# A change to a kernel

A Trainium2 kernel in raw Bass. Each change is traced through the code before it is run; then its result is given, and at the end why.

## The inputs

From the reference program:

~~~python
D_MODEL = 1024
BATCH = 1
SEQ = 256
DEPTH = 2
CHUNK = 64
N_A_LAYERS = DEPTH // 2
N_B_LAYERS = DEPTH - N_A_LAYERS
N_DENSE_LAYERS = (DEPTH + 1) // 2
N_MOE_LAYERS = DEPTH // 2
A_QK_DIM = 64
A_V_DIM = 2 * A_QK_DIM
A_HEADS = D_MODEL // (2 * A_QK_DIM)
A_QK_WIDTH = A_HEADS * 2 * A_QK_DIM
A_V_WIDTH = A_HEADS * A_V_DIM
B_HEAD_DIM = 64
B_Q_HEADS = D_MODEL // B_HEAD_DIM
B_KV_HEADS = 4
B_GROUP = B_Q_HEADS // B_KV_HEADS
WINDOW = 128
WINDOW_CHUNKS = WINDOW // CHUNK
BAND = WINDOW_CHUNKS * CHUNK
N_BUCKETS = 32
MAX_DISTANCE = 128
N_BIAS_HEADS = B_Q_HEADS
D_FF = 2816
N_EXPERTS = 8
TOP_K = 2
D_EXPERT = 3584
Q_BLOCK = 128
MOE_BLOCK = 256
ADA_SCALE = 0.5
EPS = 1e-6
NEG_INF = -1e30
kernel_name = "yoco_diffattn_swa_sink_moe_encoder"
_drawn_inputs = setup_inputs
def setup_inputs(seed: int = 0) -> dict:
    key = jax.random.key(seed)
    ks = iter(jax.random.split(key, 40))
    D = D_MODEL
    def w(shape, fan_in, scale=1.0):
        return jax.random.normal(next(ks), shape, jnp.float32) * (scale * fan_in ** -0.5)
    def gain(shape):
        return 1.0 + 0.05 * jax.random.normal(next(ks), shape, jnp.float32)
    def small(shape, s):
        return s * jax.random.normal(next(ks), shape, jnp.float32)
    return {
        "x": jax.random.normal(next(ks), (BATCH, SEQ, D), jnp.float32),
        "c": jax.random.normal(next(ks), (BATCH, D), jnp.float32),
        "ada_w": w((DEPTH, D, 6 * D), D, ADA_SCALE),
        "ada_b": small((DEPTH, 6 * D), 0.02),
        "norm_attn": gain((DEPTH, D)),
        "norm_ffn": gain((DEPTH, D)),
        "rel_bias": small((N_BUCKETS, N_BIAS_HEADS), 0.5),
        "a_w_qkv": w((N_A_LAYERS, D, 2 * A_QK_WIDTH + A_V_WIDTH), D),
        "a_q_norm": gain((N_A_LAYERS, A_QK_DIM)),
        "a_k_norm": gain((N_A_LAYERS, A_QK_DIM)),
        "a_lambda": small((N_A_LAYERS, 4, A_QK_DIM), 0.1),
        "a_subln": gain((N_A_LAYERS, A_V_DIM)),
        "a_w_o": w((N_A_LAYERS, A_V_WIDTH, D), A_V_WIDTH),
        "kv_ada_w": w((D, 2 * D), D, ADA_SCALE),
        "kv_ada_b": small((2 * D,), 0.02),
        "kv_norm": gain((D,)),
        "kv_w": w((D, 2 * B_KV_HEADS * B_HEAD_DIM), D),
        "kv_k_norm": gain((B_HEAD_DIM,)),
        "b_w_q": w((N_B_LAYERS, D, B_Q_HEADS * B_HEAD_DIM), D),
        "b_q_norm": gain((N_B_LAYERS, B_HEAD_DIM)),
        "b_sinks": small((N_B_LAYERS, B_Q_HEADS), 0.5),
        "b_w_o": w((N_B_LAYERS, B_Q_HEADS * B_HEAD_DIM, D), B_Q_HEADS * B_HEAD_DIM),
        "ffn_w_in": w((N_DENSE_LAYERS, D, 2 * D_FF), D),
        "ffn_w_out": w((N_DENSE_LAYERS, D_FF, D), D_FF),
        "moe_router_w": w((N_MOE_LAYERS, D, N_EXPERTS), D),
        "moe_router_b": small((N_MOE_LAYERS, N_EXPERTS), 0.01),
        "moe_w_in": w((N_MOE_LAYERS, N_EXPERTS, D, 2 * D_EXPERT), D),
        "moe_w_out": w((N_MOE_LAYERS, N_EXPERTS, D_EXPERT, D), D_EXPERT),
    }
def setup_inputs(seed=0):
    import zlib
    import numpy as np
    out = dict(_drawn_inputs(seed))
    spreads = {}
    factors = {'norm_attn': 3.619,
     'a_q_norm': 5.012,
     'a_k_norm': 6.124,
     'a_subln': 2.823,
     'kv_ada_b': 4.77,
     'kv_norm': 3.817,
     'kv_k_norm': 7.118,
     'b_q_norm': 8.0,
     'b_sinks': 8.0,
     'moe_router_b': 13.69}
    for name, (base, spread) in spreads.items():
        noise = np.random.default_rng([zlib.crc32(name.encode()), seed]).standard_normal(out[name].shape)
        drawn = base * np.exp(spread * noise) if base else spread * noise
        out[name] = __import__('jax').numpy.asarray(drawn.astype(out[name].dtype))
    for name, factor in factors.items():
        out[name] = (out[name] * factor).astype(out[name].dtype)
    return out
~~~

## The kernel

This version passes the check below. Parts that the changes do not touch are left out, as marked.

~~~python
import math
from contextlib import ExitStack
from itertools import islice
import concourse.bass as bass
import numpy as np
from concourse import mybir
ALU = mybir.AluOpType
ACT = mybir.ActivationFunctionType
AX = mybir.AxisListType.X
F32 = mybir.dt.float32
F32R = mybir.dt.float32r
I32 = mybir.dt.int32
P = 128
D = 1024
# ... lines 15 to 20 left out
HEADS = 8
NBIAS = 16
# ... lines 23 to 33 left out
S_BUFS = 4
# ... lines 35 to 59 left out
S_SPARE = {"A": 5, "B": 0}
# ... lines 61 to 63 left out
def ring(unit):
    return unit + sum(KT for first, _ in RING_ADA if unit >= first)
# ... lines 66 to 82 left out
        self.engine, self.sem, self.n, self.base = engine, sem, 0, None
# ... lines 84 to 87 left out
def trunk(nc, t):
    ctx = ExitStack()
    with ctx:
# ... lines 91 to 99 left out
        X = sb("X", [P, TB, D])
        H = sb("H", [P, TB, D])
        HT_HI = sb("HT_HI", [P, KT, TB * P], F32R)
        HT_LO = sb("HT_LO", [P, KT, TB * P], F32R)
        Q = sb("Q", [P, TB, D])
# ... lines 105 to 107 left out
        S = sb("S", [P, 2, 2, 256])
# ... lines 109 to 113 left out
        sinks = sb("sinks", [P, NBIAS])
# ... lines 115 to 120 left out
        sm = sb("sm", [P, S_BUFS, 16])
        neglam = sb("neglam", [P, 4])
# ... lines 123 to 129 left out
        PS = ctx.enter_context(nc.psum_tensor("PS", [P, 8, 512], F32))
# ... lines 131 to 144 left out
        def s_buf(a, n):
            if n % S_BUFS < 2:
                return S[:, n % S_BUFS, :, :]
            return MOD[:, S_SPARE[a], :].rearrange("p (n m k) -> p n m k", n=2, m=2)[:, n % 2, :, :]
        def toep_rows(h):
            j = h % TOEP_SLOTS
            place = (Q if j < TOEP_SLOTS // 2 else K)[:, :, :].rearrange("p i n -> p (i n)")
            j %= TOEP_SLOTS // 2
            return place[:, j * SPAN:(j + 1) * SPAN]
        FSIL = Q[:, 0, 0:512].rearrange("p (i f) -> p i f", i=TB)
        FACT = Q[:, 0, 512:1024].rearrange("p (i f) -> p i f", i=TB)
# ... lines 156 to 165 left out
        XT_HI = HT_HI[:, 0:4, :].rearrange("p a (b s) -> p (a b) s", b=2)
# ... lines 167 to 210 left out
        for a in "AB":
            attn[a] = {n: sem(f"{n}_{a}") for n in (
                "logits", "biased", "negmax", "expd", "probs", "pt_psum", "pt_ready", "pv", "o_ready")}
# ... lines 214 to 264 left out
        def _(sp):
            with nc.allow_non_contiguous_dma(reason="short rows of c"):
# ... lines 267 to 366 left out
        def _(pool):
# ... lines 368 to 375 left out
            for rows in (MOD[:, 2:5, :], MOD[:, 6, :]):
                pool.memset(rows, 0.0).then_inc(mod_cleared, 1)
# ... lines 378 to 395 left out
            pool.wait_ge(attn["A"]["pt_psum"], TB * HEADS)
            pool.dma_start(GB, t["norm_ffn"][0:1, :].partition_broadcast(P)).then_inc(gain_landed, 16)
            pool.wait_ge(h_ready, 2 * TB)
            for rows in (MOD[:, 0:2, :], MOD[:, 5, :], MOD[:, 7:9, :]):
                pool.memset(rows, 0.0).then_inc(mod_cleared, 1)
# ... lines 401 to 422 left out
            pool.wait_ge(attn["B"]["pt_psum"], TB * HEADS)
            pool.dma_start(GB, t["norm_ffn"][1:2, :].partition_broadcast(P)).then_inc(gain_landed, 16)
            def gathered(dst, rows, index, landed):
                pool.indirect_dma_start(dst, None, rows.ap(), bass.IndirectOffsetOnAxis(ap=index, axis=0)
# ... lines 427 to 452 left out
        @block.scalar
        def _(act):
            chain = Chain(act, x_squares)
            def pair(b):
                return PS[:, b:b + 2, :].rearrange("p b n -> p (b n)")
            def hi(u, *units):
                for k in units:
                    act.wait_ge(w_landed[u.raw(k)], u.landed(k))
                    if u.first + k >= SPLIT_SLOTS:
                        act.wait_ge(w_used, u.count(k - SPLIT_SLOTS) + 1)
                    nc.scalar.activation(WHI[:, u.split(k), :], WRAW[:, u.raw(k), :], ACT.Copy
                                         ).then_inc(w_hi, 1)
            def hi_ff_in(u, units, turn, s0=False):
                first_step = [Units(U_FF).raw(k) for k in range(FF_IN)]
                for k in units:
                    r = u.raw(k)
                    act.wait_ge(w_landed_b[r], 16 if s0 else turn * 16 + (32 if r in first_step else 16))
                    hi(u, k)
            def squares(src, i):
                chain(nc.scalar.activation(W4[:, :], src, ACT.Square, accum_out=nx[:, i, 0:1]))
            tables = [0]
            def load_table(func):
                n = tables[0]
                tables[0] += 1
                nc.scalar.activation(rt[:, 7, n:n + 1], ones[:, 0:1], func)
            roots = [0]
            def root(ap):
                roots[0] += 1
                act.wait_ge(var_ready, roots[0])
                nc.scalar.activation(ap, ap, ACT.Sqrt).then_inc(root_ready, 1)
            def norm_root():
                for i in range(TB):
                    squares(X[:, i, :], i)
                root(nx[:, :, 1:2])
            def mod_rows(slot, bank, halves_before):
                act.wait_ge(mod_sum, halves_before + 2)
                nc.scalar.activation(MOD[:, slot, :], pair(bank), ACT.Copy).then_inc(mod_ready, 2)
            def ada_row(g, bank):
                act.wait_ge(ada_pe, (g + 1) * KT)
                nc.scalar.activation(MOD[:, LATE_SLOTS[RING_ADA[g][1]], :], pair(bank), ACT.Copy
                                     ).then_inc(mod_ready, 2)
            def ht_his(use, scale=None):
                for b in range(4):
                    act.wait_ge(ht_psum, 4 * use + b + 1)
                    nc.scalar.activation(
                        HT_HI[:, 2 * b:2 * b + 2, :].rearrange("p k s -> p (k s)"), PS[:, b, :], ACT.Copy,
                        **({} if scale is None else dict(scale=scale))).then_inc(ht_hi, 1)
            def transposed(first, dst_of, col, banks, total):
                for n, bank in enumerate(banks):
                    act.wait_ge(total, first + n + 1)
                    nc.scalar.activation(dst_of(n), PS[:, bank, :], ACT.Copy, scale=gcol[:, col:col + 1]
                                         ).then_inc(qkt_ready if total is qkt_psum else kbt_ready, 1)
            def attention(a):
                sems = attn[a]
                def exps(n):
                    i, span = n // HEADS, (n // HEADS + 1) * P
                    act.wait_ge(sems["negmax"], n + 1)
                    buf, c = s_buf(a, n), sm[:, n % S_BUFS, :]
                    for m in range(2):
# ... lines 512 to 518 stand in the diff
                def copy_pt(n):
                    maps = 1 if a == "A" else 2
                    span = (n // HEADS + 1) * P
                    act.wait_ge(sems["pt_psum"], n + 1)
                    if n >= 2:
                        act.wait_ge(sems["pv"], n - 1)
                    nc.scalar.activation(PT[:, n % 2, 0:maps, 0:span],
                                         PS[:, 4 + n % 2, :].rearrange("p (m k) -> p m k", m=2)[:, 0:maps, 0:span],
                                         ACT.Copy).then_inc(sems["pt_ready"], 1)
# ... lines 528 to 535 stand in the diff
                exps(0)
                exps(1)
                for n in range(n_all):
# ... lines 539 to 548 stand in the diff
            nc.scalar.activation(condT[:, :], condT[:, :], ACT.Silu).then_inc(cond_ready, 1)
            small = [
                (gcol[0:64, 0:1], t["a_q_norm"].rearrange("l d -> d l")),
                (gcol[64:128, 0:1], t["a_q_norm"].rearrange("l d -> d l")),
                (gcol[0:64, 1:2], t["a_k_norm"].rearrange("l d -> d l")),
                (gcol[64:128, 1:2], t["a_k_norm"].rearrange("l d -> d l")),
                (gcol[:, 2:3], t["a_subln"].rearrange("l d -> d l")),
                (gcol[0:64, 3:4], t["b_q_norm"].rearrange("l d -> d l")),
                (gcol[64:128, 3:4], t["b_q_norm"].rearrange("l d -> d l")),
                (gcol[0:64, 4:5], t["kv_k_norm"].rearrange("(d o) -> d o", o=1)),
                (gcol[64:128, 4:5], t["kv_k_norm"].rearrange("(d o) -> d o", o=1)),
                (lamv, t["a_lambda"].rearrange("l a d -> l (a d)").partition_broadcast(P)),
                (sinks[:, :], t["b_sinks"].partition_broadcast(P)),
                (rb[:, :], t["moe_router_b"].partition_broadcast(P)),
                (wr[:, :].rearrange("p (k e) -> p k e", k=KT),
                 t["moe_router_w"].rearrange("l (k p) e -> p (l k) e", p=P)),
            ]
            assert len(small) == SMALL
            for dst, src in small:
                with nc.allow_non_contiguous_dma(reason="short columns of gains"):
                    act.dma_start(dst, src).then_inc(small_landed, 16)
            act.dma_start(GB, t["norm_attn"][0:1, :].partition_broadcast(P)).then_inc(gain_first, 16)
            for h in range(NBIAS):
                act.wait_ge(toep_mm, h + 1)
                if h >= TOEP_SLOTS:
                    act.wait_ge(toep_dram[h % TOEP_SLOTS], 16)
                nc.scalar.activation(toep_rows(h), PS[:, 4 + h % 4, 0:SPAN], ACT.Copy).then_inc(toep_sbuf, 1)
                act.wait_ge(toep_sbuf, h + 1)
                act.dma_start(TOEP.ap()[h], toep_rows(h)).then_inc(toep_dram[h % TOEP_SLOTS], 16)
            act.wait_ge(x_landed, 16)
            act.wait_ge(sq_read, 1)
            nc.scalar.activation(neglam[:, 0:2], neglam[:, 0:2], ACT.Exp).then_inc(sq_ready, 1)
            act.wait_ge(cst_landed, 16)
            load_table(ACT.Sqrt)
            norm_root()
            ht_his(0)
            u = Units(U_QKV)
            def block_squares(banks_of, width, count, heads):
                for i in range(TB):
                    act.wait_ge(sq_read, count + i)
                    nc.scalar.activation(W4[:, 0:width], banks_of(i), ACT.Square).then_inc(sq_ready, 1)
                    root(ss[:, i, 0:heads])
            hi(u, *range(0, 14))
            act.wait_ge(w_used, U_QKV + KT)
            block_squares(lambda i: pair(4 + 2 * i), D, 1, 16)
            hi(u, *range(14, 20))
            act.wait_ge(w_used, U_QKV + 2 * KT)
            block_squares(lambda i: pair(2 * i), D, 3, 16)
            hi(u, *range(20, 24))
            transposed(0, lambda n: Q[:, n // 2, (n % 2) * 512:(n % 2) * 512 + 512], 0, range(0, 4), qkt_psum)
            hi(u, 24, 25)
            transposed(4, lambda n: K[:, n // 2, (n % 2) * 512:(n % 2) * 512 + 512], 1, range(0, 4), qkt_psum)
            hi(u, 26, 27)
            load_table(ACT.Exp)
            act.wait_ge(w_used, U_WO)
            for i in range(TB):
                nc.scalar.activation(V[:, i, :], pair(4 + 2 * i), ACT.Copy).then_inc(v_copied, 1)
            attention("A")
            act.wait_ge(attn["A"]["o_ready"], TB * HEADS)
            block_squares(lambda i: Q[:, i, :], D, 5, 8)
            mod_rows(MOD0[2], 4, 4)
            mod_rows(MOD0[3], 6, 6)
            ht_his(1, scale=gcol[:, 2:3])
# ... lines 612 to 620 left out
            def f_at(n):
                act.wait_ge(at_psum, n)
                nc.scalar.activation(AT_HI[:, :], PS[:, 2, :], ACT.Copy).then_inc(at_hi, 1)
            def mod_half(chunk, half):
                act.wait_ge(mod_sum, 2 * (ADA_EARLY + chunk) + 1 + half)
                row = MOD[:, LATE_SLOTS[chunk], half * 512:half * 512 + 512]
                nc.scalar.activation(row, PS[:, 3, :], ACT.Copy).then_inc(mod_ready, 1)
# ... lines 628 to 654 left out
            for i in range(TB):
                nc.scalar.activation(KV[:, i, 256:512], PS[:, 4 + i, 256:512], ACT.Copy)
# ... lines 657 to 665 left out
            transposed(8, lambda n: Q[:, n // 2, (n % 2) * 512:(n % 2) * 512 + 512], 3, range(0, 4), qkt_psum)
            attention("B")
            ht_his(5)
            hi(u, *range(13, 20))
            nc.scalar.activation(wr_hi[:, :], wr[:, :], ACT.Copy).then_inc(wr_hi_ready, 1)
# ... lines 671 to 677 left out
            nc.scalar.activation(by_expert, PS[0:N_EXP, 4, 0:TB * P], ACT.Copy).then_inc(r_sbuf, 1)
# ... lines 679 to 681 left out
            def moe(p):
                steps0 = MOE_STEPS * p
                def xt(e, last=None):
# ... lines 685 to 687 left out
                    nc.scalar.activation(XT_HI.rearrange("p k s -> p (k s)"), pair(5), ACT.Copy
# ... lines 689 to 692 left out
                def at(s):
                    act.wait_ge(e_at_psum, s + (steps0 + 1))
                    nc.scalar.activation(AT_HI[:, :], PS[:, 2, :], ACT.Copy).then_inc(e_at_hi, 1)
# ... lines 696 to 722 left out
        def _(dve):
            chain = Chain(dve, dve_chain)
            V_ = nc.vector
            def bc(ap, n):
                return ap.unsqueeze(2).broadcast_to([ap.shape[0], ap.shape[1], n])
# ... lines 728 to 732 left out
            def products(n0, row, ks):
                for k in ks:
                    dve.wait_ge(ada_landed[k % ADA_SLOTS], n0 * (16 // ADA_SLOTS) + 16 * (k // ADA_SLOTS + 1))
                    if k or not isinstance(n0, int) or n0:
                        dve.wait_ge(ada_used, n0 + k)
                    V_.scalar_tensor_tensor(row, ADA[:, k % ADA_SLOTS, :], condT[:, k:k + 1], row,
                                            ALU.mult, ALU.add).then_inc(ada_used, 1)
            roots = [0]
            def await_root():
                roots[0] += 1
                dve.wait_ge(root_ready, roots[0])
            def rms(squares):
                dve.wait_ge(x_squares, squares)
                V_.tensor_scalar(nx[:, :, 1:2], nx[:, :, 0:1], 1.0 / D, EPS, ALU.mult, ALU.add
                                 ).then_inc(var_ready, 1)
                await_root()
                chain(V_.reciprocal(nx[:, :, 1:2], nx[:, :, 1:2]))
            def fold(scale_slot, scale, gains):
                if gains == 1:
                    dve.wait_ge(gain_first, 16)
                else:
                    dve.wait_ge(gain_landed, 16 * (gains - 1))
                V_.scalar_tensor_tensor(MOD[:, scale_slot, :], scale, 1.0, GB,
                                        ALU.add, ALU.mult).then_inc(gain_used, 1)
            def norm(scale_slot, shift, gains):
                dve.wait_ge(gain_used, gains)
                for i in range(TB):
                    chain(V_.scalar_tensor_tensor(H[:, i, :], X[:, i, :], nx[:, i, 1:2], MOD[:, scale_slot, :],
                                                  ALU.mult, ALU.mult))
                    V_.tensor_tensor(H[:, i, :], H[:, i, :], shift, ALU.add
                                     ).then_inc(h_ready, 1)
            def ht_los(use, scale=None):
                for b in range(4):
                    dve.wait_ge(ht_hi, 4 * use + b + 1)
                    dst = HT_LO[:, 2 * b:2 * b + 2, :].rearrange("p k s -> p (k s)")
                    high = f32(HT_HI[:, 2 * b:2 * b + 2, :].rearrange("p k s -> p (k s)"))
                    if scale is None:
                        V_.tensor_tensor(dst, PS[:, b, :], high, ALU.subtract).then_inc(ht_lo, 1)
                    else:
                        V_.scalar_tensor_tensor(dst, PS[:, b, :], scale, high, ALU.mult, ALU.subtract
                                                ).then_inc(ht_lo, 1)
            def head_norm(count, heads, width, src_of, dst_of, done, squares_wide=None):
                for i in range(TB):
                    dve.wait_ge(sq_ready, count + i + 1)
                    chain(V_.tensor_reduce(ss[:, i, 0:heads],
                                           W4[:, 0:heads * width].rearrange("p (h d) -> p h d", h=heads),
                                           axis=AX, op=ALU.add))
                    V_.tensor_scalar(ss[:, i, 0:heads], ss[:, i, 0:heads], 1.0 / width, EPS,
                                     ALU.mult, ALU.add).then_inc(var_ready, 1)
                    await_root()
                    V_.reciprocal(ss[:, i, 0:heads], ss[:, i, 0:heads]).then_inc(sq_read, 1)
                    dve.wait_ge(sq_read, count + i + 1)
                    for dst in dst_of(i):
                        last = V_.tensor_tensor(dst, src_of(i), bc(ss[:, i, 0:heads], width), ALU.mult)
                        last.then_inc(done, 1)
            def attention(a):
                sems = attn[a]
                def biased(n):
                    i, h = n // HEADS, n % HEADS
                    span = (i + 1) * P
# ... lines 793 to 809 stand in the diff
                    buf = s_buf(a, n)
# ... lines 811 to 832 stand in the diff
                    V_.tensor_tensor(X[:, i, :], X[:, i, :], tmp_of(i), ALU.add).then_inc(x_new, 1)
            def pair(b):
                return PS[:, b:b + 2, :].rearrange("p b n -> p (b n)")
            V_.memset(MOD[:, 0:2, :], 0.0).then_inc(mod_clear, 1)
            dve.wait_ge(mod_clear, 1)
            dve.wait_ge(modb_first, 16)
            dve.wait_ge(cond_ready, 1)
            products(0, MOD[:, MOD0[0], :], range(KT))
            dve.wait_ge(small_landed, 16 * SMALL)
            lv = lamv.rearrange("p (a b d) -> p a b d", a=2, b=2)
            chain(V_.tensor_tensor(lv[:, :, 0, :], lv[:, :, 0, :], lv[:, :, 1, :], ALU.mult))
            V_.tensor_reduce(neglam[:, 0:2], lv[:, :, 0, :], axis=AX, op=ALU.add).then_inc(sq_read, 1)
            products(KT, MOD[:, MOD0[1], :], range(0, 4))
# ... lines 846 to 851 stand in the diff
            products(KT, MOD[:, MOD0[1], :], range(4, 6))
            rms(2)
            products(KT, MOD[:, MOD0[1], :], range(6, 8))
            dve.wait_ge(mod_sum, 4)
            fold(MOD0[1], pair(6), 1)
            norm(MOD0[1], pair(4), 1)
            ht_los(0)
            u = Units(U_QKV)
            dve.wait_ge(modb_landed, 32)
            rest = iter([(c, k) for c in range(2, ADA_EARLY) for k in range(KT)])
            def lo_and_products(k, n):
                lo(u, k)
                for _ in range(n):
                    c, kt = next(rest)
                    products(c * KT, MOD[:, MOD0[c], :], (kt,))
            for k in range(0, 14):
                lo_and_products(k, 0 if k < 4 else 1)
            for j in range(TOEP_SLOTS):
                dve.wait_ge(toep_dram[j], 16 * (NBIAS // TOEP_SLOTS + (j < NBIAS % TOEP_SLOTS)))
            def heads_of(ap, h):
                return ap.rearrange("p (h d) -> p h d", h=h)
            head_norm(1, 16, 64, lambda i: heads_of(pair(4 + 2 * i), 16),
                      lambda i: [heads_of(Q[:, i, :], 16)], qk_norm)
            for k in range(14, 20):
                lo_and_products(k, 1)
            head_norm(3, 16, 64, lambda i: heads_of(pair(2 * i), 16),
                      lambda i: [heads_of(K[:, i, :], 16)], qk_norm)
            for k in range(20, 24):
                lo_and_products(k, 2)
            assert next(rest, None) is None
            lo(u, *range(24, 28))
            dve.wait_ge(bias_landed, 16)
            dve.wait_ge(bias_masked, 1)
            attention("A")
            dve.wait_ge(attn["A"]["o_ready"], TB * HEADS)
            head_norm(5, 8, P, lambda i: heads_of(Q[:, i, :], 8), lambda i: [heads_of(Q[:, i, :], 8)], h_ready)
            ht_los(1, scale=gcol[:, 2:3])
            lo(u, *range(28, 36))
            dve.wait_ge(w_used, U_FF)
            dve.wait_ge(mod_ready, 4)
            residual(lambda i: pair(4 + 2 * i), MOD0[2], lambda i: H[:, i, :])
            dve.wait_ge(mod_sum, 10)
            fold(MOD0[4], pair(0), 2)
            rms(4)
            norm(MOD0[4], MOD[:, MOD0[3], :], 2)
            ht_los(2)
            def f_act(n):
                dve.wait_ge(silu_ready, n)
                V_.tensor_tensor(FACT, FSIL, PS[:, 0:2, FC:2 * FC], ALU.mult).then_inc(act_ready, 1)
            def f_at(n):
                dve.wait_ge(at_hi, n)
                V_.tensor_tensor(AT_LO[:, :], PS[:, 2, :], f32(AT_HI[:, :]), ALU.subtract).then_inc(at_ready, 1)
            f_act(1)
            dve.wait_ge(modb_landed, 64)
            first = U_FF + FF_IN
            late = iter([divmod(n, KT) for n in range((LATE_SHIFT_F + 1) * KT)])
            def late_products(n):
                for c, k in islice(late, n):
                    products((ADA_EARLY + c) * KT, MOD[:, LATE_SLOTS[c], :], (k,))
# ... lines 911 to 940 left out
            head_norm(9, 16, 64, lambda i: heads_of(pair(4 + 2 * i), 16),
                      lambda i: [heads_of(Q[:, i, :], 16)], qk_norm)
            dve.wait_ge(bias_masked, 4)
            attention("B")
# ... lines 945 to 960 left out
            chain(V_.tensor_tensor(W4[:, 256:384], ident, iota, ALU.mult))
            chain(V_.tensor_reduce(tokid[:, 0:1], W4[:, 256:384], axis=AX, op=ALU.add))
# ... lines 963 to 973 left out
            chain(V_.tensor_tensor(equal, equal, lower, ALU.mult))
            chain(V_.tensor_tensor(above, above, equal, ALU.add))
            chain(V_.tensor_reduce(rank, above, axis=AX, op=ALU.add))
            V_.tensor_scalar(mask, rank, 1.5, None, ALU.is_lt).then_inc(mask_ready, 1)
            chain(V_.tensor_reduce(small[:, 0:2], logits, axis=AX, op=ALU.max))
            V_.tensor_tensor(ex, logits, bc(small[:, 0:2], N_EXP), ALU.subtract).then_inc(r_shift, 1)
            dve.wait_ge(r_exp, 1)
            dve.wait_ge(mask_ready, 1)
            chain(V_.tensor_tensor(ex, ex, mask, ALU.mult))
            chain(V_.tensor_reduce(small[:, 2:4], ex, axis=AX, op=ALU.add))
            chain(V_.reciprocal(small[:, 4:6], small[:, 2:4]))
            chain(V_.tensor_tensor(wt, ex, bc(small[:, 4:6], N_EXP), ALU.mult))
            dve.wait_ge(pos_psum, 1)
            chain(V_.tensor_copy(rt[:, 5, :], PS[:, 6, 0:16]))
            chain(V_.tensor_reduce(small[0:1, 6:7], PS[0:1, 6, 16:24], axis=AX, op=ALU.max))
            V_.tensor_scalar(flag[:, :], small[0:1, 6:7], float(P), None, ALU.is_gt).then_inc(flag_ready, 1)
            def moe(p):
# ... lines 991 to 994 left out
                for e in range(N_EXP):
                    for i in range(TB):
                        V_.tensor_scalar(SEL[:, e, i, :], iota, pos[:, i, e:e + 1], mask[:, i, e:e + 1],
                                         ALU.is_equal, ALU.mult).then_inc(sel_ready, 1)
                def rows():
# ... lines 1000 to 1004 left out
                    chain(V_.scalar_tensor_tensor(at3, first_row, float(TB * P), pos, ALU.mult, ALU.add))
                    for k in range(2):
                        chain(V_.tensor_scalar(chosen, rank2, float(k), None, ALU.is_equal))
                        chain(V_.tensor_tensor(part, chosen, at, ALU.mult))
                        chain(V_.tensor_reduce(small[:, 8 + 2 * k:10 + 2 * k], part3, axis=AX, op=ALU.add))
                        chain(V_.tensor_tensor(part, chosen, wt2, ALU.mult))
                        chain(V_.tensor_reduce(small[:, 12 + 2 * k:14 + 2 * k], part3, axis=AX, op=ALU.add))
# ... lines 1012 to 1025 left out
                def y(e, last):
# ... lines 1027 to 1029 left out
                    V_.tensor_tensor(Y, pair(3), MOD[:, MOD1[5], :], ALU.mult).then_inc(ey_ready, 1)
# ... lines 1031 to 1034 left out
                def act(s):
                    dve.wait_ge(e_silu, s + (steps0 + 1))
                    V_.tensor_tensor(EACT, ESIL, PS[:, 1, :], ALU.mult).then_inc(e_act, 1)
# ... lines 1038 to 1067 left out
                if not p:
                    rows()
# ... lines 1070 to 1078 left out
                y(e, base + (MOE_STEPS - 1) * E_UNITS + E_OUT)
            over = overflow_flag(dve)
            dve.wait_ge(mod_ready, 4 + 2 * (LATE_GATE_F + 1))
            moe(0)
            with dve.If(over > 0):
                moe(1)
                dve.nop()
            for i in range(TB):
                dve.wait_ge(picked[i], 32)
                chain(V_.scalar_tensor_tensor(PICKED[i][0], PICKED[i][0], tok_w[:, 2 * i:2 * i + 1], X[:, i, :],
                                              ALU.mult, ALU.add))
                V_.scalar_tensor_tensor(PICKED[i][1], PICKED[i][1], tok_w[:, 2 * i + 1:2 * i + 2], PICKED[i][0],
                                        ALU.mult, ALU.add).then_inc(out_ready, 1)
        @block.tensor
        def _(pe):
            def mm(out, a, b, start=True, stop=True):
                return nc.tensor.matmul(out, a, b, start=start, stop=stop)
            def split_mm(out, a_hi, a_lo, w_hi_ap, w_lo_ap, start, stop):
                mm(out, a_hi, w_hi_ap, start, False)
                mm(out, a_hi, w_lo_ap, False, False)
                return mm(out, a_lo, w_hi_ap, False, stop)
            def split_ready(u, k):
                pe.wait_ge(w_lo, u.count(k) + 1)
            def project(u, k0, bank, ks=range(KT)):
                for k in ks:
                    split_ready(u, k0 + k)
                    s = u.split(k0 + k)
                    for i in range(TB):
                        rows = slice(i * P, i * P + P)
                        for half in range(2):
                            cols = slice(half * 512, half * 512 + 512)
                            last = split_mm(PS[:, bank + 2 * i + half, :], HT_HI[:, k, rows], HT_LO[:, k, rows],
                                            WHI[:, s, cols], WLO[:, s, cols], k == 0, k == KT - 1)
                    last.then_inc(w_used, 1)
            def ht_transposes(src, ready, counts):
                for i in range(TB):
                    pe.wait_ge(ready, counts[i])
                    for k in range(KT):
                        at = (k % 2) * 256 + i * P
                        last = nc.tensor.transpose(PS[:, k // 2, at:at + P], src[:, i, k * P:(k + 1) * P], ident)
                        if i == TB - 1 and k % 2:
                            last.then_inc(ht_psum, 1)
            def block_transposes(src, first_bank, total):
                for n in range(4):
                    i, hb = n // 2, n % 2
                    for h in range(4):
                        c = hb * 512 + h * P
                        last = nc.tensor.transpose(PS[:, first_bank + n, h * P:(h + 1) * P],
                                                   src[:, i, c:c + P], ident)
                    last.then_inc(total, 1)
            def attention(a):
                sems = attn[a]
                def logits(n):
                    i, h = n // HEADS, n % HEADS
                    if n >= 2:
                        pe.wait_ge(sems["biased"], n - 1)
                    for m in range(2):
                        rows = slice(m * 64, m * 64 + 64)
                        if a == "A":
# ... lines 1138 to 1148 stand in the diff
                        for kt in range(i + 1):
                            at = m * 256 + kt * P
                            last = nc.tensor.transpose(PS[:, 4 + n % 2, at:at + P],
                                                       s_buf(a, n)[:, m, kt * P:(kt + 1) * P], ident)
                    last.then_inc(sems["pt_psum"], 1)
                def products(n):
                    i, h = n // HEADS, n % HEADS
                    pe.wait_ge(sems["pt_ready"], n + 1)
                    if n >= 2:
                        pe.wait_ge(sems["o_ready"], n - 1)
                    bank = 6 + n % 2
                    if a == "A":
                        for kt in range(i + 1):
                            last = mm(PS[:, bank, 0:P], PT[:, n % 2, 0, kt * P:(kt + 1) * P],
                                      V[:, kt, h * P:(h + 1) * P], kt == 0, kt == i)
                    else:
                        j = h // 2
                        for m in range(2):
                            for kt in range(i + 1):
                                last = mm(PS[:, bank, m * 64:(m + 1) * 64], PT[:, n % 2, m, kt * P:(kt + 1) * P],
                                          KV[:, kt, 256 + j * 64:256 + (j + 1) * 64], kt == 0, kt == i)
                    last.then_inc(sems["pv"], 1)
                n_all = TB * HEADS
                logits(0)
                logits(1)
                logits(2)
                if a == "A":
                    pe.wait_ge(v_copied, TB)
                for n in range(n_all):
                    if n + 3 < n_all:
                        logits(n + 3)
# ... lines 1180 to 1185 stand in the diff
                if h >= 4:
                    pe.wait_ge(toep_sbuf, h - 3)
                mm(PS[:, 4 + h % 4, 0:SPAN], relb[:, h:h + 1].broadcast_to([32, P]), onehot).then_inc(toep_mm, 1)
            pe.wait_ge(cst_landed, 16)
            def mod_sums(c, slot, bank):
                pe.wait_ge(ada_used, KT * (c + 1))
                for half in range(2):
                    mm(PS[:, bank + half, :], ones, MOD[:, slot, half * 512:half * 512 + 512]
                       ).then_inc(mod_sum, 1)
            def ada_on_pe(g, bank):
                slot = LATE_SLOTS[RING_ADA[g][1]]
                pe.wait_ge(modb_landed, 64)
                for half in range(2):
                    mm(PS[:, bank + half, :], ones, MOD[:, slot, half * 512:half * 512 + 512], True, False)
                for k in range(KT):
                    place = ring_ada(g * KT + k)
                    raw = place % RAW_SLOTS
                    pe.wait_ge(w_landed[raw], 16 * (place // RAW_SLOTS + 1))
                    for half in range(2):
                        last = mm(PS[:, bank + half, :], condT[:, k:k + 1].broadcast_to([P, P]),
                                  WRAW[:, raw, half * 512:half * 512 + 512], False, k == KT - 1)
                    last.then_inc(ada_pe, 1)
            pe.wait_ge(toep_sbuf, NBIAS)
            mod_sums(0, MOD0[0], 4)
            mod_sums(1, MOD0[1], 6)
            u = Units(U_QKV)
            ht_transposes(H, h_ready, (1, 2))
            pe.wait_ge(ht_lo, 4)
            project(u, 0, 4)
            project(u, KT, 0)
            pe.wait_ge(qk_norm, 2)
            project(u, 2 * KT, 4, range(0, 4))
            pe.wait_ge(qk_norm, 4)
            block_transposes(Q, 0, qkt_psum)
            project(u, 2 * KT, 4, range(4, 6))
            pe.wait_ge(qkt_ready, 4)
            block_transposes(K, 0, qkt_psum)
            project(u, 2 * KT, 4, range(6, KT))
            pe.wait_ge(qkt_ready, 8)
            attention("A")
            mod_sums(2, MOD0[2], 4)
            pe.wait_ge(attn["A"]["o_ready"], TB * HEADS)
            mod_sums(3, MOD0[3], 6)
            ht_transposes(Q, h_ready, (3, 4))
            pe.wait_ge(ht_lo, 8)
            pe.wait_ge(mod_ready, 4)
            project(Units(U_WO), 0, 4)
            mod_sums(4, MOD0[4], 0)
            ht_transposes(H, h_ready, (5, 6))
            pe.wait_ge(ht_lo, 12)
            def f_in(u, k0, ks, first, last):
                for k in ks:
                    split_ready(u, k0 + k)
                    s = u.split(k0 + k)
                    for kt in range(2):
                        cols, kk = slice(kt * 512, kt * 512 + 512), 2 * k + kt
                        for i in range(TB):
                            rows = slice(i * P, i * P + P)
                            x = split_mm(PS[:, i, :], HT_HI[:, kk, rows], HT_LO[:, kk, rows], WHI[:, s, cols],
# ... lines 1245 to 1253 left out
            def f_out(u, k0, c, start, stop):
                split_ready(u, k0)
                s = u.split(k0)
                for i in range(TB):
                    rows = slice(c * 256 + i * P, c * 256 + i * P + P)
                    for half in range(2):
                        cols = slice(half * 512, half * 512 + 512)
                        last = split_mm(PS[:, 4 + 2 * i + half, :], AT_HI[:, rows], AT_LO[:, rows],
# ... lines 1262 to 1264 left out
            def mod_half(chunk, half):
# ... lines 1266 to 1269 left out
                mm(PS[:, 3, :], ones, row).then_inc(mod_sum, 1)
# ... lines 1271 to 1302 left out
            for k in range(KT // 2):
                split_ready(u, k)
                s = u.split(k)
                for kt in range(2):
                    cols, kk = slice(kt * 512, kt * 512 + 512), 2 * k + kt
                    for i in range(TB):
                        rows = slice(i * P, i * P + P)
                        last = split_mm(PS[:, 4 + i, :], HT_HI[:, kk, rows], HT_LO[:, kk, rows], WHI[:, s, cols],
# ... lines 1311 to 1325 left out
            block_transposes(Q, 0, qkt_psum)
            pe.wait_ge(qkt_ready, 12)
            attention("B")
            ht_transposes(Q, attn["B"]["o_ready"], (HEADS, TB * HEADS))
# ... lines 1330 to 1336 left out
            for k in range(KT):
                e = slice(k * N_EXP, (k + 1) * N_EXP)
                last = split_mm(PS[0:N_EXP, 4, 0:TB * P], wr_hi[:, e], wr_lo[:, e], HT_HI[:, k, :], HT_LO[:, k, :],
# ... lines 1340 to 1348 left out
            mm(PS[:, 6, 0:8], tri, m0)
            mm(PS[:, 6, 8:16], ones, m0, True, False)
            mm(PS[:, 6, 8:16], tri, m1, False, True)
            mm(PS[:, 6, 16:24], ones, m0, True, False)
            mm(PS[:, 6, 16:24], ones, m1, False, True).then_inc(pos_psum, 1)
            def moe(p):
                steps0 = MOE_STEPS * p
                pe.wait_ge(sel_ready, TB * N_EXP * p + TB)
                def gather_first():
                    for k in range(KT):
                        out = PS[:, 5 + k // 4, (k % 4) * P:(k % 4) * P + P]
                        for i in range(TB):
                            last = mm(out, H[:, i, k * P:(k + 1) * P], SEL[:, 0, i, :], i == 0, i == 1)
                    last.then_inc(g_psum, 1)
                def slots():
                    pe.wait_ge(sel_ready, TB * N_EXP * (p + 1))
                    for e in range(N_EXP):
                        for i in range(TB):
                            last = mm(PS[:, 7, e:e + 1], SEL[:, e, i, :], tokid[:, i:i + 1], i == 0, i == 1)
# ... lines 1368 to 1374 left out
                def e_in(u, ks):
                    for k in ks:
# ... lines 1377 to 1381 left out
                        mm(PS[:, 0, :], xh, WHI[:, s, gate], start, False)
                        mm(PS[:, 0, :], xh, WLO[:, s, gate], False, False)
                        mm(PS[:, 1, :], xh, WHI[:, s, up], start, False)
                        mm(PS[:, 1, :], xh, WLO[:, s, up], False, False)
                        mm(PS[:, 0, :], xl, WHI[:, s, gate], False, stop)
                        last = mm(PS[:, 1, :], xl, WHI[:, s, up], False, stop)
# ... lines 1388 to 1393 left out
                def e_out(u, k0, s, start, stop):
                    pe.wait_ge(e_at, s + (steps0 + 1))
                    for c in range(4):
                        split_ready(u, k0 + c)
                        slot, rows = u.split(k0 + c), slice(c * P, (c + 1) * P)
                        for half in range(2):
                            cols = slice(half * 512, half * 512 + 512)
                            last = split_mm(PS[:, 3 + half, :], AT_HI[:, rows], AT_LO[:, rows],
# ... lines 1402 to 1480 left out
~~~

## The check

Each version is built for the chip and then run in the instruction-level simulator with its race detector on. The run must end, and the outputs must be finite and agree with the reference within bounds. A version can fail by a data race, a semaphore race, a deadlock, NaN or inf, wrong values, a read of memory that it has not written, or a refusal by the build. The simulator fills memory that was never written with NaN and refuses most reads of bytes that still belong to an earlier tile. The race detector takes semaphore waits and drains, with what follows from them, as order. Queue order serves between TensorE's matmuls and transposes, except in the row-tile case below; on another engine it does not order a compute instruction's write after an earlier compute instruction's read, whatever the distance. It also counts as data races, when nothing orders them, two engines on one PSUM bank and 32-partition quadrant, reads included; two matmuls from different row tiles of one tiling mode into one bank and quadrant; and two Pool instructions in which different Q7 cores both read or both write the same 16 partitions, the cores being counted from each operand's start partition. A wait on an engine's compute instruction covers its earlier compute instructions. Most reads of SBUF or PSUM bytes last written under another tensor's name are refused, padding included.

## Change 1, to the kernel above

~~~diff
--- before.py
+++ after.py
@@ -512,7 +512,7 @@
                         if a == "B":
                             nc.scalar.activation(c[:, 6 + m:7 + m],
                                                  sinks[:, 2 * (n % HEADS) + m:2 * (n % HEADS) + m + 1], ACT.Exp,
-                                                 bias=c[:, 2 + m:3 + m])
+                                                 bias=c[:, 2 + m:3 + m], scale=-1.0)
                         nc.scalar.activation(buf[:, m, 0:span], buf[:, m, 0:span], ACT.Exp,
                                              bias=c[:, 2 + m:3 + m],
                                              accum_out=c[:, 4 + m:5 + m]).then_inc(sems["expd"], 1)
@@ -528,8 +528,8 @@
                 def copy_o(n):
                     i, h = n // HEADS, n % HEADS
                     act.wait_ge(sems["pv"], n + 1)
-                    nc.scalar.activation(Q[:, i, h * P:(h + 1) * P], PS[:, 6 + n % 2, 0:P], ACT.Copy
-                                         ).then_inc(sems["o_ready"], 1)
+                    nc.scalar.activation(Q[:, i, h * P:(h + 1) * P], PS[:, 6 + n % 2, 0:P], ACT.Copy,
+                                         scale=sm[:, n % S_BUFS, 8:9]).then_inc(sems["o_ready"], 1)
                 n_all = TB * HEADS
                 if a == "B":
                     load_table(ACT.Exp)
@@ -539,10 +539,11 @@
                     if n + 2 < n_all:
                         exps(n + 2)
                     copy_pt(n)
-                    if n:
+                    if n and a == "A":
                         copy_o(n - 1)
                 load_table(ACT.Sqrt)
-                copy_o(n_all - 1)
+                if a == "A":
+                    copy_o(n_all - 1)
             act.dma_start(relb[:, :], t["rel_bias"]).then_inc(toep_in, 16)
             act.dma_start(onehot, t["onehot"]).then_inc(toep_in, 16)
             act.wait_ge(c_landed, 16)
@@ -793,17 +794,20 @@
                     dve.wait_ge(sems["logits"], n + 1)
                     if n >= S_BUFS:
                         dve.wait_ge(sems["pt_psum"], n - S_BUFS + 1)
-                    b, buf = 2 * (n % 2), s_buf(a, n)
-                    V_.tensor_tensor(buf[:, :, 0:span], PS[:, b:b + 2, 0:span],
+                    buf = s_buf(a, n)
+                    V_.tensor_tensor(buf[:, :, 0:span],
+                                     PS[:, 0:2, n % 2 * 256:n % 2 * 256 + span],
                                      BIAS[:, 2 * h:2 * h + 2, 2 * P - span:], ALU.add
                                      ).then_inc(sems["biased"], 1)
                     dve.wait_ge(sems["biased"], n + 1)
                     mx, nm = sm[:, n % S_BUFS, 0:2], sm[:, n % S_BUFS, 2:4]
-                    chain(V_.tensor_reduce(mx, buf[:, :, 0:span], axis=AX, op=ALU.max))
-                    if a == "B":
-                        chain(V_.tensor_tensor(mx, mx, sinks[:, 2 * h:2 * h + 2], ALU.max))
-                    V_.tensor_scalar(nm, mx, -1.0, None, ALU.mult).then_inc(sems["negmax"], 1)
-                def probs(n):
+                    if a == "A":
+                        V_.tensor_reduce(nm, buf[:, :, 0:span], axis=AX, op=ALU.max, negate=True
+                                         ).then_inc(sems["negmax"], 1)
+                    else:
+                        chain(V_.tensor_reduce(mx, buf[:, :, 0:span], axis=AX, op=ALU.max, negate=True))
+                        V_.tensor_tensor(nm, mx, sinks[:, 2 * h:2 * h + 2], ALU.min).then_inc(sems["negmax"], 1)
+                def totals(n):
                     span = (n // HEADS + 1) * P
                     dve.wait_ge(sems["expd"], 2 * n + 2)
                     total, r = sm[:, n % S_BUFS, 4:6], sm[:, n % S_BUFS, 8:10]
@@ -811,22 +815,31 @@
                     s0, s1 = buf[:, 0, 0:span], buf[:, 1, 0:span]
                     if a == "A":
                         chain(V_.reciprocal(r, total))
-                        chain(V_.tensor_tensor(r[:, 1:2], r[:, 1:2], neglam[:, 2:3], ALU.mult))
-                        chain(V_.tensor_scalar(s0, s0, r[:, 0:1], None, ALU.mult))
+                        chain(V_.scalar_tensor_tensor(r[:, 1:2], r[:, 1:2], neglam[:, 2:3], total[:, 0:1],
+                                                      ALU.mult, ALU.mult))
                         V_.scalar_tensor_tensor(s0, s1, r[:, 1:2], s0, ALU.mult, ALU.add
                                                 ).then_inc(sems["probs"], 1)
                     else:
                         chain(V_.tensor_tensor(r, total, sm[:, n % S_BUFS, 6:8], ALU.add))
                         chain(V_.reciprocal(r, r))
-                        V_.tensor_tensor(buf[:, :, 0:span], buf[:, :, 0:span], bc(r, span), ALU.mult
-                                         ).then_inc(sems["probs"], 1)
+                def scaled_o(n):
+                    i, h = n // HEADS, n % HEADS
+                    dve.wait_ge(sems["pv"], n + 1)
+                    V_.tensor_tensor(Q[:, i, h * P:(h + 1) * P].rearrange("p (m d) -> p m d", m=2),
+                                     PS[:, 6 + n % 2, 0:P].rearrange("p (m d) -> p m d", m=2),
+                                     bc(sm[:, n % S_BUFS, 8:10], 64), ALU.mult).then_inc(sems["o_ready"], 1)
                 n_all = TB * HEADS
                 biased(0)
                 biased(1)
                 for n in range(n_all):
                     if n + 2 < n_all:
                         biased(n + 2)
-                    probs(n)
+                    totals(n)
+                    if a == "B" and n >= 2:
+                        scaled_o(n - 2)
+                if a == "B":
+                    scaled_o(n_all - 2)
+                    scaled_o(n_all - 1)
             def residual(banks_of, gate_slot, tmp_of):
                 for i in range(TB):
                     chain(V_.tensor_tensor(tmp_of(i), banks_of(i), MOD[:, gate_slot, :], ALU.mult))
@@ -846,6 +859,7 @@
             dve.wait_ge(sq_ready, 1)
             chain(V_.tensor_tensor(neglam[:, 2:3], neglam[:, 1:2], neglam[:, 0:1], ALU.subtract))
             chain(V_.tensor_scalar(neglam[:, 2:3], neglam[:, 2:3], -LAM_INIT, None, ALU.add))
+            chain(V_.tensor_scalar(sinks[:, :], sinks[:, :], -1.0, None, ALU.mult))
             chain(V_.tensor_scalar(gcol[:, 0:1], gcol[:, 0:1], 64 ** -0.5, None, ALU.mult))
             chain(V_.tensor_scalar(gcol[:, 3:4], gcol[:, 3:4], 64 ** -0.5, None, ALU.mult))
             chain(V_.tensor_scalar(gcol[:, 2:3], gcol[:, 2:3], 1.0 - LAM_INIT, None, ALU.mult))
@@ -1138,11 +1152,15 @@
                             keys = K[rows, 0:i + 1, h * P:(h + 1) * P]
                         else:
                             keys = KBT[rows, h // 2, 0:(i + 1) * P]
-                        last = mm(PS[:, 2 * (n % 2) + m, 0:(i + 1) * P], Q[rows, i, h * P:(h + 1) * P], keys)
+                        last = mm(PS[:, m, n % 2 * 256:n % 2 * 256 + (i + 1) * P],
+                                  Q[rows, i, h * P:(h + 1) * P], keys)
                     last.then_inc(sems["logits"], 1)
                 def transposes(n):
                     i = n // HEADS
-                    pe.wait_ge(sems["probs"], n + 1)
+                    if a == "A":
+                        pe.wait_ge(sems["probs"], n + 1)
+                    else:
+                        pe.wait_ge(sems["expd"], 2 * n + 2)
                     if n >= 2:
                         pe.wait_ge(sems["pt_ready"], n - 1)
                     for m in range(1 if a == "A" else 2):
@@ -1180,6 +1198,8 @@
                     transposes(n)
                     if n:
                         products(n - 1)
+                    for _ in range(2):
+                        mm(PS[:, 2, :], HT_HI[:, 0, 0:P], HT_HI[:, 0:2, :].rearrange("p k s -> p (k s)"))
                 products(n_all - 1)
             pe.wait_ge(toep_in, 32)
             for h in range(NBIAS):
~~~

### Trace

1. Hunks in diff order.
 - `exps`, B only: the sink exponential gains `scale=-1.0`; reads `sinks` and `c[:, 2+m]`, writes `c[:, 6+m]`.
 - `copy_o`: gains `scale=sm[:, n % S_BUFS, 8:9]`; reads banks 6 and 7, writes `Q`, increments `o_ready`.
 - ACT loop: `copy_o` now runs for A only.
 - `biased`: reads `PS[:, 0:2, n % 2 * 256 ...]` instead of `PS[:, b:b + 2, 0:span]`; the maxima are negated in the reduce.
 - `totals` replaces `probs`: A folds `total0` into `r1`, and B no longer writes `buf`.
 - New `scaled_o` on the Vector queue for B: reads bank 6 or 7, writes `Q`, increments `o_ready`.
 - `sinks` is negated in place, once.
 - `logits` writes `PS[:, m, n % 2 * 256 ...]`: banks 0 and 1 for every n, instead of 0,1 and 2,3 in turn.
 - `transposes` in B waits on `expd` instead of `probs`.
 - Two extra matmuls per trip into `PS[:, 2, :]`, reading `HT_HI`.

2. Sink sign. `chain(V_.tensor_scalar(sinks[:, :], sinks[:, :], -1.0, ...))` stores -s, after `dve.wait_ge(small_landed, 16 * SMALL)`. In B, `mx` is -max(logits), and `nm = min(mx, -s)` equals -max(max, s). The exponential computes exp(-1·(-s) + nm) = exp(s + nm). Does ACT read `sinks` before the negation? `exps` waits for `negmax`, whose Vector increment comes long after the negation, which is chained. The values hold.

3. A's rescaling. The old result was s0·r0 + s1·r1·neglam. Now `r1` becomes r1·neglam·total0, so s0 + s1·r1 times r0 at `copy_o` gives the same, r0·total0 being 1. `r[:, 0:1]` is column 8 of `sm`, which is the operand of `copy_o`; the Trainium skill's ScalarE page allows a [128,1] pointer scale. The reciprocal is finished before ACT reads it: `probs` comes after the chained operations, then `pt_psum`, `pt_ready` and `pv` follow from it.

4. Is column 8 overwritten before `copy_o(n)` reads it? `sm` has 4 slots, so `totals(n+4)` is the next writer. It waits `expd >= 2(n+4)+2`, an increment of `exps(n+4)`, issued in ACT trip n+2. `copy_o(n)` is issued in trip n+1, earlier on that in-order queue, and a wait on an ACT compute instruction covers its earlier compute ones. Ordered.

5. B's output. `scaled_o(n-2)` follows `totals(n)`, with r chained. For n = 15 the loop serves 13, then the tail serves 14 and 15: 16 increments of `o_ready`, the count that `ht_transposes(Q, ..., (HEADS, TB * HEADS))` expects. `totals(n+4)` comes after `scaled_o(n)` on the queue. It writes column 8 that `scaled_o` read; `totals(n+4)` comes only after the wait in `scaled_o(n+1)` and others, and its `expd(n+4)` wait leads back through `biased(n+4)` to no completion of `scaled_o(n)` by itself. However, PE `products(n+2)` waits `o_ready >= n+1`, and `scaled_o(n+1)` precedes `totals(n+4)`; that route covers only up to `products(n+1)`, which waits `o_ready >= n`, so it reaches `scaled_o(n-1)`. Another route: `biased(n+4)` precedes `totals(n+4)` and waits `logits`; `logits(n+5)`, awaited by `biased(n+5)` before `totals(n+3)`, sits in PE trip n+2, after `products(n)` only. Whether the detector's chained operations close this Vector-to-Vector write after read depends on the left-out `Chain` lines: the first chained write of `totals(n+4)` targets r directly. This stays a possible order gap and is not needed for the verdict.

6. Deadlock in B? PE trip n runs `logits(n+3)` (needs `biased(n+1)`), `transposes(n)` (needs `exps(n)`), `products(n-1)` (needs `scaled_o(n-3)`). The Vector queue reaches `scaled_o(n-3)` after `totals(n-1)`, which needs `exps(n-1)`; `biased(n+1)` precedes that and needs `logits(n+1)` from PE trip n-2. No cycle.

7. B's transposes now read unnormalised `buf` after `expd`; `biased(n)` still waits `pt_psum >= n-3` before reusing the slot, and `totals` reads no `buf` in B. Closed.

8. The extra matmuls. `HT_HI` is written as float32r by `ht_his` and is not rewritten until after attention A. Bank 2 is no longer read by `biased`; its former readers in A, the K transposes' copies, finish under `pe.wait_ge(qkt_ready, 8)`. In B `qkt_ready >= 12` covers them. The moving operand is 512 wide, one bank. No fault there.

9. Now the logits banks. Question: is PE kept off banks 0 and 1 while the Vector engine reads them? The writer is `mm(PS[:, m, n % 2 * 256 ...])`, guarded by `if n >= 2: pe.wait_ge(sems["biased"], n - 1)`, i.e. until `biased(n-2)` is done. The reader is `biased(n)`, after `dve.wait_ge(sems["logits"], n + 1)`, over `PS[:, 0:2, ...]`.
 - First trips: `logits(0)` writes banks 0 and 1, columns 0:128, and raises `logits` to 1. `logits(1)` has no wait and writes banks 0 and 1, columns 256:384. `biased(0)` may start at `logits` = 1 and reads banks 0 and 1, columns 0:128, on all 128 partitions. Neither waits for the other.
 - Middle, n = 8: `logits(8)` waits `biased >= 7`, so `biased(6)` is done, but `biased(7)`, needing only `logits >= 8`, may be reading banks 0 and 1 at columns 256:384 while `logits(8)` writes columns 0:256 of the same banks.
 - Last: `logits(15)` waits `biased >= 14`; `biased(14)` needs only `logits >= 15` and is unordered with it.

10. Do disjoint columns help? The Trainium skill's page on PSUM says two engines on one bank and 32-partition quadrant collide whatever the columns, TensorE writes against VectorE reads included. The old code put consecutive n into banks 0,1 and 2,3, so the wait of distance two sufficed; the new one shares the banks while keeping the distance. No other wait on the printed lines separates the pair: `v_copied` comes after `logits(2)`, and `bias_landed` only delays the Vector start.

11. Row tiles: m = 0 rows 0:64 always go to bank 0, m = 1 to bank 1, so no two row tiles share a bank. `start` clearing the bank's bits harms nothing, since each logits matmul is single.

12. Weighing. Arithmetic, sink signs, counts and operand forms hold. The pair `logits(1)` against `biased(0)` in attention A, on banks 0 and 1, has no order on any schedule and recurs for each n; it is met before anything in B. The forecast is a data race by PSUM bank conflict.

Verdict before the run: it fails with a data race (chance of passing: 3 in 100).

### Result

The version failed with a data race.

~~~text
PsumBankConflict: PSUM bank conflict (core 0): DVE READ(PS) and the earlier PE WRITE(PS) both use PSUM bank 0, partitions 0-31, and nothing orders them: the earlier instruction is PE instruction #359 and engine DVE is only synchronized with PE instructions through #358.
Prior Instruction I-5845 :  PE Matmult out=[dt.float32@PS_set+256:[[4096, 128], [1, 128]]] in=[dt.float32@MOD_set+7296:[[9216, 64], [1, 128]], dt.float32@Q_set+128:[[2048, 64], [1, 128]]] start_tensor_calc=True stop_tensor_calc=True tile_size=(64, 128) tile_position=(0, 0) 
Current Instruction I-3409 : DVE TensorTensor wait:S[logits_A]>=1 out=[dt.float32@S_set:[[1024, 128], [256, 2], [1, 128]]] in=[dt.float32@PS_set:[[4096, 128], [512, 2], [1, 128]], dt.float32@SHR_set+128:[[4096, 128], [256, 2], [1, 128]]] op=AluOpType.add  update:S[biased_A]++1
~~~

## Trying a fix

Step 9, first trips: PE #359, writing `PS_set+256` from `Q_set+128`, is `logits(1)`, m = 0; the DVE read waiting `logits_A>=1`, covering only #358, is `biased(0)`. Both use bank 0. `logits(n)` must wait for `biased(n-1)`; packing each n into one bank would mix row tiles.

~~~diff
--- before.py
+++ after.py
@@ -1145,6 +1145,6 @@
                 def logits(n):
                     i, h = n // HEADS, n % HEADS
-                    if n >= 2:
-                        pe.wait_ge(sems["biased"], n - 1)
+                    if n:
+                        pe.wait_ge(sems["biased"], n)
                     for m in range(2):
                         rows = slice(m * 64, m * 64 + 64)
~~~

Each `logits(n)` now follows the read in `biased(n-1)`, and `biased(n)` already follows `logits(n)`, so banks 0 and 1 change hands in order for A and B. PE trip n needs `biased(n+2)`, which needs PE work only through trip n-1, so no cycle arises. Step 5's gap is likely closed by the self-waits in `biased` and by `Chain`. The remaining risk is a hidden fault in B's new output path or the extra bank 2 matmuls. Chance of passing: 84 in 100.

The patched version passed the check.

The pass confirms the cause: the patch puts the missing order in place. It was seen in the simulator; no run on a chip is shown. Given shared banks it adds no needless order. Given up is `logits(n+1)` writing while `biased(n)` reads. The bank choice is another place: the former pairs keep that overlap but take bank 2 from the extra matmuls. The arithmetic passed within the check's bounds. The forecast's remark on `Chain` rests on left-out lines.

## Why change 1 failed

Two engines may not use one PSUM bank and 32-partition quadrant unordered, whatever the columns; the check states this, and so does the Trainium skill's PSUM page. Before the change, neighbouring heads alternated between banks 0,1 and 2,3, so a wait two heads back sufficed. On a chip the harm comes where the accesses overlap in time: that page measures `PSUM_COLLISION` with wrong reads even at disjoint columns.

The trace in hindsight. Step 9 decided it, with step 10 supplying the column rule; its counts at n = 8 and n = 15 recount correctly. Its word "only" there leaves out that `biased(7)` and `biased(14)` also wait for `pt_psum`, at 4 and 11. Those waits reach back to `transposes(3)` and `transposes(10)`, issued before `logits(8)` and `logits(15)`, so they do not order the pairs.

Step 5 is false where it says that the order "depends on the left-out `Chain` lines" for n up to 10. There `scaled_o(n)` is issued in Vector trip n+2, and `biased(n+5)` in trip n+3 waits on its own `biased` increment, which covers it before `totals(n+4)`. Only `scaled_o(11)` before `totals(15)` leans on the chained operations of `totals(14)`. The failing run stopped earlier; the patched version passed with that stretch unchanged, so the detector found the pair ordered there.

To carry over. When a change packs alternating PSUM buffers into different columns of the same banks, check that the producer's wait covers the immediately preceding read, since TensorE writes and Vector reads conflict by bank and quadrant.
